# A change to a kernel

A Trainium2 kernel in Tile. Each change is traced through the code before it is run; then its result is given, and at the end why.

## The inputs

From the reference program:

~~~python
D_MODEL = 2048
BATCH = 1
SEQ = 256
DEPTH = 2
CHUNK = 64
MIX_A = D_MODEL
MIX_B = D_MODEL
MIX = MIX_A + MIX_B
H_A = 8
DV_A = MIX_A // H_A
DK_A = DV_A // 2
QK_A = H_A * DK_A
H_B = 8
DB = MIX_B // H_B
CONV_W = 4
LRU_C = 8.0
EPS = 1e-6
SEG_SIZES = [2 * QK_A, MIX_A, MIX_A, MIX_A, H_A, H_A, MIX_B, MIX_B]
SPLIT_AT = [int(s) for s in np.cumsum(SEG_SIZES)[:-1]]
N_IN = int(sum(SEG_SIZES))
kernel_name = "hymba_style_mlstm_rglru_trunk"
_drawn_inputs = setup_inputs
def setup_inputs(seed: int = 0) -> dict:
    key = jax.random.key(seed)
    ks = jax.random.split(key, 20)
    f32 = jnp.float32
    n = lambda k, shp: jax.random.normal(k, shp, f32)
    u_lam = jax.random.uniform(ks[13], (DEPTH, MIX_B), f32, 0.9, 0.999)
    s_lam = u_lam ** (1.0 / LRU_C)
    return {
        "x": n(ks[0], (BATCH, SEQ, D_MODEL)),
        "norm_g": 1.0 + 0.02 * n(ks[1], (DEPTH, D_MODEL)),
        "w_in": n(ks[2], (DEPTH, D_MODEL, N_IN)) * (D_MODEL ** -0.5),
        "i_bias": 0.1 * n(ks[3], (DEPTH, H_A)),
        "f_bias": jnp.linspace(3.0, 6.0, H_A, dtype=f32)[None, :] + 0.1 * n(ks[4], (DEPTH, H_A)),
        "qk_conv": n(ks[5], (DEPTH, CONV_W, 2 * QK_A)) * (CONV_W ** -0.5),
        "head_norm_g": 1.0 + 0.02 * n(ks[6], (DEPTH, MIX_A)),
        "lru_conv_w": n(ks[7], (DEPTH, CONV_W, MIX_B)) * (CONV_W ** -0.5),
        "lru_conv_b": 0.02 * n(ks[8], (DEPTH, MIX_B)),
        "w_a": n(ks[9], (DEPTH, H_B, DB, DB)) * (DB ** -0.5),
        "b_a": 0.02 * n(ks[10], (DEPTH, MIX_B)),
        "w_x": n(ks[11], (DEPTH, H_B, DB, DB)) * (DB ** -0.5),
        "b_x": 0.02 * n(ks[12], (DEPTH, MIX_B)),
        "lam": jnp.log(s_lam) - jnp.log1p(-s_lam),
        "w_out": n(ks[14], (DEPTH, MIX, D_MODEL)) * (MIX ** -0.5),
        "final_g": 1.0 + 0.02 * n(ks[15], (D_MODEL,)),
    }
def setup_inputs(seed=0):
    import zlib
    import numpy as np
    out = dict(_drawn_inputs(seed))
    spreads = {}
    factors = {'i_bias': 27.637, 'head_norm_g': 4.782, 'b_a': 64.0, 'b_x': 39.946, 'final_g': 7.561}
    for name, (base, spread) in spreads.items():
        noise = np.random.default_rng([zlib.crc32(name.encode()), seed]).standard_normal(out[name].shape)
        drawn = base * np.exp(spread * noise) if base else spread * noise
        out[name] = __import__('jax').numpy.asarray(drawn.astype(out[name].dtype))
    for name, factor in factors.items():
        out[name] = (out[name] * factor).astype(out[name].dtype)
    return out
~~~

## The kernel

This version passes the check below. Parts that the changes do not touch are left out, as marked.

~~~python
from collections import deque
from contextlib import ExitStack
import concourse.bass as bass
import concourse.tile as tile
from concourse import mybir
from concourse.masks import make_identity
from concourse._compat import with_exitstack
F32 = mybir.dt.float32
F32R = mybir.dt.float32r
AF = mybir.ActivationFunctionType
ALU = mybir.AluOpType
AX = mybir.AxisListType
PSUM = bass.MemoryType.PSUM
P = 128
D = 2048
T = 256
KT = D // P
DEPTH = 2
NH = 8
NG = 4
EPS = 1e-6
DK_SCALE = 128.0 ** -0.5
C_QK, C_V, C_O, C_Z, C_XB, C_ZB = 0, 2048, 4096, 6144, 8208, 10256
O_NG, O_HG, O_QKW, O_LW, O_LB, O_BA, O_BX, O_LAM, NPAR = 0, 16, 32, 96, 160, 176, 192, 208, 224
AHEAD = 3
def _plan():
    plan = []
    for l in range(DEPTH):
        for g in range(NG):
            mid = g if 0 < g < NG - 1 else None
            for n, kind in enumerate(("o", "v", "qk", "xb")):
                plan.append(("in", l, kind, g))
                if g > 0 and (n < 2 or mid):
                    plan.append(("out", l, g - 1, n))
            plan += [("in", l, "z", g), ("gate", l, g), ("in", l, "zb", g)]
        plan += [("out", l, NG - 2, 2), ("out", l, NG - 2, 3)]
        if l + 1 < DEPTH:
            plan += [("out", l, NG - 1, c) for c in range(4)]
        else:
            plan.append(("last", l, NG - 1))
    return plan
@with_exitstack
def tile_trunk(ctx, tc, x, xt, par, gw, gb, ws, final_g, out):
    nc = tc.nc
    V, S, G, PE = nc.vector, nc.scalar, nc.gpsimd, nc.tensor
    const = ctx.enter_context(tc.tile_pool(name="const", bufs=1))
    wraw = ctx.enter_context(tc.tile_pool(name="wraw", bufs=3))
    wsp = ctx.enter_context(tc.tile_pool(name="wsp", bufs=4))
    act = ctx.enter_context(tc.tile_pool(name="act", bufs=1))
    work = ctx.enter_context(tc.tile_pool(name="work", bufs=1))
    small = ctx.enter_context(tc.tile_pool(name="small", bufs=2))
    dram = ctx.enter_context(tc.tile_pool(name="dram", bufs=1, space=bass.MemoryType.DRAM))
    ps_main = ctx.enter_context(tc.tile_pool(name="ps_main", bufs=2, space=PSUM))
    ps_aux = ctx.enter_context(tc.tile_pool(name="ps_aux", bufs=4, space=PSUM))
    def aux(name):
        return ps_aux.tile([P, 512], F32, tag="aux", name=name)
    warm = const.tile([P, 1], F32, name="warm")
    V.memset(warm, 0.0)
    S.copy(out=warm, in_=warm)
    x_acc = act.tile([P, 2, D], F32, tag="xacc", name="x_acc")
# ... lines 61 to 63 left out
    pars = const.tile([P, DEPTH, NPAR], F32, name="pars")
    S.dma_start(out=pars[:, 0, 0:16], in_=par[:, 0:16])
    S.dma_start(out=pars[:, 0, 16:NPAR], in_=par[:, 16:NPAR])
    S.dma_start(out=pars[:, 1, :], in_=par[:, NPAR : 2 * NPAR])
    XTAGS = ("sA", "sC", "sD", "sE")
    def load_xt(c, b):
        if b == 0:
            xT_parts.append(work.tile([P, 4, T], F32, tag=XTAGS[c], name=f"xp{c}"))
# ... lines 72 to 84 left out
    gbs = const.tile([NH, DEPTH, 2], F32, name="gbs")
    gwr = [small.tile([P, KT, 16], F32, tag="gwr", name=f"gwr{l}") for l in range(DEPTH)]
    ident = const.tile([P, P], F32, name="ident")
    make_identity(nc, ident)
    ones = const.tile([P, P], F32, name="ones")
    G.memset(ones, 1.0)
    epst = const.tile([P, 1], F32, name="epst")
    G.memset(epst, EPS)
    gwp = const.tile([P, KT, 104], F32R, name="gwp")
    G.memset(gwp.bitcast(F32), 0.0)
    def tt_(o, a, b, op):
        return V.tensor_tensor(out=o, in0=a, in1=b, op=op)
    def stt(o, a, s, b, op0, op1):
        return V.scalar_tensor_tensor(out=o, in0=a, scalar=s, in1=b, op0=op0, op1=op1)
    def ts_(o, a, s1, op0, s2=None, op1=None):
        if s2 is None:
            return V.tensor_scalar(out=o, in0=a, scalar1=s1, scalar2=None, op0=op0)
        return V.tensor_scalar(out=o, in0=a, scalar1=s1, scalar2=s2, op0=op0, op1=op1)
    def log1p_exp_half(x_, tl):
        z = tl("z")
        stt(z, x_, -1.0, x_, ALU.mult, ALU.min)
        S.activation(out=z, in_=z, func=AF.Exp)
        d = tl("d")
        ts_(d, z, 2.0, ALU.add)
        V.reciprocal(out=d, in_=d)
# ... lines 110 to 113 left out
        p = d
        ts_(p, s2, 1.0 / 15, ALU.mult)
        for c in (13, 11, 9, 7, 5, 3):
            stt(p, p, 1.0 / c, s2, ALU.add, ALU.mult)
        stt(p, p, 1.0, s, ALU.add, ALU.mult)
        return p
    sp4 = const.tile([P, DEPTH, 16], F32, name="sp4")
    lam = pars[:, :, O_LAM : O_LAM + 16]
    def tl_lam(nm):
        return small.tile([P, DEPTH, 16], F32, tag=f"lam_{nm}", name=f"lam_{nm}", bufs=1)
    def lam_gen():
        ql = log1p_exp_half(lam, tl_lam)
        nl = tl_lam("n")
        ts_(nl, lam, -4.0, ALU.mult, 0.0, ALU.max)
        stt(sp4, ql, 8.0, nl, ALU.mult, ALU.add)
        yield 1.5
    bg = deque()
    def pump(budget):
        while bg and budget > 0:
            try:
                c = next(bg[0])
            except StopIteration:
                bg.popleft()
                continue
            if c is None:
                break
            budget -= c
    def require(key):
        while key not in st:
            try:
                next(bg[0])
            except StopIteration:
                bg.popleft()
    def drain():
        while bg:
            for _ in bg.popleft():
                pass
    halves = []
    st = {"nload": 0}
    def load_unit(n):
        raw = wraw.tile([P, 2048], F32, tag="raw", name="raw")
        u = st["nload"]
        st["nload"] += 1
        if n < 4:
            w = 512 if n == 0 else 1024
            for o in range(0, 2048, w):
                if o % 1024 == 0:
                    load_xt(n, o // 1024)
                nc.sync.dma_start(out=raw[:, o : o + w], in_=ws[u][:, o : o + w])
        else:
            nc.sync.dma_start(out=raw, in_=ws[u])
        return raw
    def add_unit(mms, before=None, after=None):
        box = {}
        for i in range(2):
            halves.append(dict(box=box, i=i, mm=mms[i], split=None,
                               before=before if i == 0 else None, after=after if i == 1 else None))
    def prepare(hf):
# ... lines 172 to 179 left out
        H = wsp.tile([P, 1024], F32R, tag="H", name="wH")
        L = wsp.tile([P, 1024], F32R, tag="L", name="wL")
# ... lines 182 to 186 left out
    def mm_a(acc, aH, aL, k0, first, last):
        def f(H, L):
            Hv = H.rearrange("p (k c) -> p k c", k=2)
            Lv = L.rearrange("p (k c) -> p k c", k=2)
            a_H, a_L, ps = aH(), aL(), acc()
            for k in range(2):
                kt = k0 + k
                for t in range(2):
                    tsl = slice(P * t, P * t + P)
                    s = first and k == 0
                    e = last and k == 1
                    PE.matmul(ps[:, t, :], a_H[:, kt, tsl], Hv[:, k, :], start=s, stop=False)
                    PE.matmul(ps[:, t, :], a_H[:, kt, tsl], Lv[:, k, :], start=False, stop=False)
                    PE.matmul(ps[:, t, :], a_L[:, kt, tsl], Hv[:, k, :], start=False, stop=e)
        return f
# ... lines 202 to 218 left out
    def chunk_in(l, kind, g, postfn, beforefn=None):
        def make_acc():
            box = {}
            def acc():
                if "t" not in box:
                    box["t"] = ps_main.tile([P, 2, 512], F32, tag="acc", name="acc")
                return box["t"]
            return acc
        if kind in ("qk", "xb", "zb"):
            for s_ in range(2):
                acc = make_acc()
                for u in range(2):
                    mms = [mm_b(acc, 8 * u + 4 * i, u == 0 and i == 0, u == 1 and i == 1) for i in range(2)]
                    add_unit(mms, after=(lambda acc=acc, s_=s_: postfn(acc(), s_)) if u == 1 else None)
        else:
            acc = make_acc()
            for u in range(4):
                mms = [mm_a(acc, lambda: st["x"][:, :, 0], lambda: st["x"][:, :, 1], 4 * u + 2 * i,
                            u == 0 and i == 0, u == 3 and i == 1) for i in range(2)]
                add_unit(mms, before=beforefn if u == 0 else None,
                         after=(lambda: postfn(acc())) if u == 3 else None)
    def bc(ap2, n):
        return ap2.unsqueeze(1).to_broadcast([P, n, T])
    def rms_stats():
        ss = st["ss"]
        ms = small.tile([P, 2], F32, tag="ms", name="ms")
        V.tensor_reduce(out=ms, in_=ss, axis=AX.X, op=ALU.add)
        rstd = small.tile([P, 2], F32, tag="rstd", name="rstd")
        S.activation(out=rstd, in_=ms, func=AF.Sqrt, bias=epst, scale=1.0 / D)
        V.reciprocal(out=rstd, in_=rstd)
        st["rstd"] = rstd
    def rms_bcast():
        rstd = st["rstd"]
        dg = work.tile([P, 2, P], F32, tag="sF", name="dg")
        for t in range(2):
            ts_(dg[:, t, :], ident, rstd[:, t : t + 1], ALU.mult)
        ps = aux("ps_rb")
        PE.matmul(ps[:, 0:T], ones, dg.rearrange("p t c -> p (t c)"), start=True, stop=True)
        rb = small.tile([P, T], F32, tag="rb", name="rb", bufs=1)
        V.tensor_copy(out=rb, in_=ps[:, 0:T])
        st["rb"] = rb
    def new_ss():
        st["ss"] = small.tile([P, 2, 4], F32, tag="ss", name="ss", bufs=1)
    def square_sum(c):
        for t in range(2):
            junk = work.tile([P, 512], F32, tag="sF", name="junk")
            S.activation(out=junk, in_=x_acc[:, t, 512 * c : 512 * c + 512], func=AF.Square,
                         accum_out=st["ss"][:, t, c : c + 1])
    def conv(padt, o, ct, wcol, l, bias, oc=None):
        oc = ct if oc is None else oc
        wv = pars[:, l, wcol : wcol + 4]
        if bias is None:
            S.activation(out=o[:, oc, :], in_=padt[:, ct, 0:T], func=AF.Copy, scale=wv[:, 0:1])
        else:
            S.activation(out=o[:, oc, :], in_=padt[:, ct, 0:T], func=AF.Identity, scale=wv[:, 0:1], bias=bias)
        for j in range(1, 4):
            stt(o[:, oc, :], padt[:, ct, j : j + T], wv[:, j : j + 1], o[:, oc, :], ALU.mult, ALU.add)
    def evac_b(o, acc):
        S.copy(out=o, in_=acc[:, :, 0:T])
        tt_(o, o, acc[:, :, T : 2 * T], ALU.add)
        tt_(o, o, bc(st["rb"], 2), ALU.mult)
    def evac_pad(acc):
        padt = work.tile([P, 2, 260], F32, tag="pad", name="padt", bufs=2)
        G.memset(padt[:, :, 0:3], 0.0)
        evac_b(padt[:, :, 3 : 3 + T], acc)
        return padt
    nG_d = [dram.tile([NH, T], F32, name=f"nG_d{l}") for l in range(DEPTH)]
    def gates(l):
        gr = gwr[l]
        for s in range(2):
            hs, ls = slice(32 * s, 32 * s + 8), slice(64 + 32 * s, 72 + 32 * s)
            S.copy(out=gwp[:, :, hs], in_=gr[:, :, 8 * s : 8 * s + 8])
            tt_(gwp[:, :, ls], gr[:, :, 8 * s : 8 * s + 8], gwp.bitcast(F32)[:, :, hs], ALU.subtract)
    def gates_mm(l):
        ps = aux("ps_g")
        o = ps[0:104, 0:T]
        for kt in range(KT):
            PE.matmul(o, gwp[:, kt, :], st["x"][:, kt, 0, :], start=kt == 0, stop=False)
            PE.matmul(o, gwp[:, kt, :], st["x"][:, kt, 1, :], start=False, stop=kt == KT - 1)
        st["ps_g"] = ps
    def gates_gen(l):
        ps, rb = st["ps_g"], st["rb"]
        def sc(nm):
            return small.tile([NH, T], F32, tag=f"sc_{nm}", name=f"sc_{nm}", bufs=1)
        gi, x_ = sc("i"), sc("f")
        t_ = sc("z")
        tt_(x_, ps[32:40, 0:T], rb[32:40, :], ALU.mult)
        tt_(t_, ps[96:104, 0:T], rb[96:104, :], ALU.mult)
        stt(x_, x_, gbs[:, l, 1:2], t_, ALU.add, ALU.add)
        t_ = sc("s")
        tt_(gi, ps[0:8, 0:T], rb[0:8, :], ALU.mult)
        tt_(t_, ps[64:72, 0:T], rb[64:72, :], ALU.mult)
        tt_(gi, gi, t_, ALU.add)
        yield 0.6
        q = log1p_exp_half(x_, sc)
        yield 4
        ts_(q, q, -2.0, ALU.mult)
        stt(x_, x_, 0.0, q, ALU.min, ALU.add)
        Fc = sc("z")
        V.tensor_tensor_scan(out=Fc, data0=ones[0:NH, 0:1].to_broadcast([NH, T]), data1=x_, initial=0.0, op0=ALU.mult, op1=ALU.add)
        sT = small.tile([64, T], F32, tag="sT", name="sT", bufs=1)
        G.memset(sT, 0.0)
        stt(sT[0:8, :], gi, gbs[:, l, 0:1], Fc, ALU.add, ALU.subtract)
        Gm = sc("s")
        V.tensor_tensor_scan(out=Gm, data0=sT[0:8, :], data1=sT[0:8, :], initial=0.0, op0=ALU.max, op1=ALU.max)
        stt(sT[32:40, :], Fc, -1.0, Gm, ALU.mult, ALU.subtract)
        nG = sc("d")
        ts_(nG, Gm, -1.0, ALU.mult)
        nc.gpsimd.dma_start(out=nG_d[l], in_=nG)
        st["sT"] = sT
        yield 3
    def gates_tr():
        sT = st["sT"]
        yield None
        yield None
        yield None
        pt = aux("ps_sT")
        for t in range(2):
            PE.transpose(out=pt[:, 64 * t : 64 * t + 64], in_=sT[:, P * t : P * t + P], identity=ident[0:64, 0:64])
        ptv = pt[:, 0:128].rearrange("p (t c) -> p t c", t=2)
        aT = small.tile([P, 2, NH], F32, tag="aT", name="aT", bufs=1)
        em = small.tile([P, 2, NH], F32, tag="em", name="em", bufs=1)
        V.tensor_copy(out=aT, in_=ptv[:, :, 0:8])
        S.activation(out=em, in_=ptv[:, :, 32:40], func=AF.Exp)
        st["aT"], st["em"] = aT, em
        yield 0.3
    def e_gen(l, g):
        nb = small.tile([P, 2, T], F32, tag="nb", name="nb", bufs=1)
        src = nG_d[l][2 * g : 2 * g + 2, :].rearrange("h t -> (h t)").partition_broadcast(P)
        nc.gpsimd.dma_start(out=nb.rearrange("p h t -> p (h t)"), in_=src)
        yield None
        yield None
        E = small.tile([P, 2, 384], F32, tag="E", name="E", bufs=1)
        aT = st["aT"]
        for h in range(2):
            S.activation(out=E[:, h, 0:256], in_=nb[:, h, :], func=AF.Exp, bias=aT[:, 0, 2 * g + h : 2 * g + h + 1])
            S.activation(out=E[:, h, 256:384], in_=nb[:, h, 128:256], func=AF.Exp,
                         bias=aT[:, 1, 2 * g + h : 2 * g + h + 1])
        for h in range(2):
            for o in (0, 256):
                G.affine_select(out=E[:, h, o : o + 128], in_=E[:, h, o : o + 128], pattern=[[1, 128]],
                                compare_op=ALU.is_ge, fill=0.0, base=0, channel_multiplier=-1)
        st["E", l, g] = E
        yield 0.1
    def mm3(o, aH, aL, bH, bL, first=True, last=True):
        PE.matmul(o, aH, bH, start=first, stop=False)
        PE.matmul(o, aH, bL, start=False, stop=False)
        PE.matmul(o, aL, bH, start=False, stop=last)
    def o_post(l, g, acc):
        so = work.tile([P, 2, 512], F32, tag="sA", name="so")
        rstd = st["rstd"]
        for t in range(2):
            S.activation(out=so[:, t, :], in_=acc[:, t, :], func=AF.Sigmoid, scale=rstd[:, t : t + 1])
        st["so"] = so
    def v_post(l, g, acc):
        vH = work.tile([P, 2, 2, 258], F32R, tag="sB", name="vH")
        vL = work.tile([P, 2, 2, 258], F32R, tag="sF", name="vL")
        rstd = st["rstd"]
        G.memset(vH.bitcast(F32)[:, :, :, 256:258], 1.0)
        G.memset(vL.bitcast(F32)[:, :, :, 256:258], 0.0)
        for t in range(2):
            av = acc[:, t, :].rearrange("p (h c) -> p h c", h=2)
            S.activation(out=vH[:, t, :, 0:256], in_=av, func=AF.Copy, scale=rstd[:, t : t + 1])
            stt(vL[:, t, :, 0:256], av, rstd[:, t : t + 1], vH.bitcast(F32)[:, t, :, 0:256], ALU.mult, ALU.subtract)
        st["v"] = (vH, vL)
        bg.append(e_gen(l, g))
    def qk_post(l, g, acc, h):
        padt = evac_pad(acc)
        def gen():
            qc = work.tile([P, 2, T], F32, tag="c4", name="qc", bufs=2)
            sg = work.tile([P, 2, T], F32, tag="sC", name="qsg")
            for ct in range(2):
                conv(padt, qc, ct, O_QKW + 4 * (8 * ct + 2 * g + h), l, None)
                yield 1.2
            S.activation(out=sg, in_=qc, func=AF.Sigmoid)
            tt_(qc, qc, sg, ALU.mult)
            yield 0.6
            q = work.tile([P, 2, 2, T], F32R, tag="xcs", name="qks")
            S.copy(out=q[:, :, 0, :], in_=qc)
            tt_(q[:, :, 1, :], qc, q.bitcast(F32)[:, :, 0, :], ALU.subtract)
            yield 0.6
            yield None
            E, em, so, (vH, vL) = st["E", l, g], st["em"], st["so"], st["v"]
            ps = aux("ps_S")
            for o_, ss_, ts__ in ((0, slice(0, 128), slice(0, 256)), (256, slice(128, 256), slice(128, 256))):
                mm3(ps[:, o_ : o_ + ts__.stop - ts__.start], q[:, 1, 0, ss_], q[:, 1, 1, ss_],
                    q[:, 0, 0, ts__], q[:, 0, 1, ts__])
            Pt = work.tile([P, 384], F32, tag="Pt", name="Pt")
            stt(Pt, ps[:, 0:384], DK_SCALE, E[:, h, :], ALU.mult, ALU.mult)
            PH = work.tile([P, 384], F32R, tag="sD", name="PH")
            PL = work.tile([P, 384], F32R, tag="sC", name="PL")
            S.copy(out=PH, in_=Pt)
            tt_(PL, Pt, PH.bitcast(F32), ALU.subtract)
            yield 1.0
            yield None
            yield None
            if h == 0:
                st["hh"] = work.tile([P, 2, 2, 256], F32, tag="sE", name="hh")
                st["mv"] = small.tile([P, 2, 2, 2], F32, tag="mv", name="mv", bufs=1)
            hh, mv = st["hh"], st["mv"]
            for t in range(2):
                pn = aux("ps_n")
                o = pn[:, 0:258]
                a = slice(P * t, P * t + P)
                mm3(o, PH[:, a], PL[:, a], vH[:, 0, h, :], vL[:, 0, h, :], last=t == 0)
                if t == 1:
                    mm3(o, PH[:, 256:384], PL[:, 256:384], vH[:, 1, h, :], vL[:, 1, h, :], first=False)
                dn = small.tile([P, 1], F32, tag="dn", name="dn")
                stt(dn, pn[:, 256:257], -1.0, em[:, t, 2 * g + h : 2 * g + h + 1], ALU.mult, ALU.max)
                tt_(dn, dn, pn[:, 256:257], ALU.max)
                V.reciprocal(out=dn, in_=dn)
                stt(hh[:, t, h, :], pn[:, 0:256], dn, so[:, t, 256 * h : 256 * h + 256], ALU.mult, ALU.mult)
                bs = small.tile([P, 6], F32, tag="bs", name="bs")
                V.bn_stats(out=bs, in_=hh[:, t, h, :])
                V.bn_aggr(out=mv[:, t, h, :], in_=bs)
                yield 1.1
            if h == 0:
                return
            sd = small.tile([P, 2, 2], F32, tag="sd", name="sd", bufs=1)
            S.activation(out=sd, in_=mv[:, :, :, 1], func=AF.Sqrt, bias=epst)
            V.reciprocal(out=sd, in_=sd)
            for hd in range(2):
                for t in range(2):
                    ts_(hh[:, t, hd, :], hh[:, t, hd, :], mv[:, t, hd, 0:1], ALU.subtract, sd[:, t, hd : hd + 1],
                        ALU.mult)
            st["hh", l, g] = hh
            yield 1.0
        bg.append(gen())
    def z_post(l, g, acc):
        rstd = st["rstd"]
        sz = work.tile([P, 2, 512], F32, tag="sC", name="sz")
        za = work.tile([P, 2, 512], F32, tag="sD", name="za")
        for t in range(2):
            S.activation(out=sz[:, t, :], in_=acc[:, t, :], func=AF.Sigmoid, scale=rstd[:, t : t + 1])
            stt(za[:, t, :], acc[:, t, :], rstd[:, t : t + 1], sz[:, t, :], ALU.mult, ALU.mult)
        yH = act.tile([P, 4, T], F32R, tag="yaH", name="yaH", bufs=2)
        yL = act.tile([P, 4, T], F32R, tag="yaL", name="yaL", bufs=2)
        st["ya", l, g] = (yH, yL)
        def gen():
            hh = st["hh", l, g]
            hf = hh.rearrange("p t h c -> p t (h c)")
            tt_(hf, hf, za, ALU.mult)
            yield 1.1
            yield None
            for b in range(2):
                pt = aux("ps_ty")
                for c in range(2):
                    ct = 2 * b + c
                    for t in range(2):
                        PE.transpose(out=pt[:, 256 * c + P * t : 256 * c + P * t + P],
                                     in_=hf[:, t, P * ct : P * ct + P], identity=ident)
                for c in range(2):
                    ct = 2 * b + c
                    hg = pars[:, l, O_HG + 4 * g + ct : O_HG + 4 * g + ct + 1]
                    src = pt[:, 256 * c : 256 * c + 256]
                    S.activation(out=yH[:, ct, :], in_=src, func=AF.Copy, scale=hg)
                    stt(yL[:, ct, :], src, hg, yH.bitcast(F32)[:, ct, :], ALU.mult, ALU.subtract)
                yield 0.8
        bg.append(gen())
    def xb_post(l, g, acc, s_):
        padt = evac_pad(acc)
        def gen():
            if s_ == 0:
                st["xcf"] = work.tile([P, 4, T], F32, tag="c4", name="xc", bufs=2)
                st["xcs"] = work.tile([P, 4, 2, T], F32R, tag="xcs", name="xcs")
            xc, xs = st["xcf"], st["xcs"]
            for ct in range(2):
                tix = 4 * g + 2 * s_ + ct
                conv(padt, xc, ct, O_LW + 4 * tix, l, pars[:, l, O_LB + tix : O_LB + tix + 1], oc=2 * s_ + ct)
                yield 1.2
            sl_ = slice(2 * s_, 2 * s_ + 2)
            S.copy(out=xs[:, sl_, 0, :], in_=xc[:, sl_, :])
            tt_(xs[:, sl_, 1, :], xc[:, sl_, :], xs.bitcast(F32)[:, sl_, 0, :], ALU.subtract)
            if s_ == 1:
                st["xc", l, g] = (xc, xs)
            yield 0.6
        bg.append(gen())
    def gate_half(l, g, which):
        def f(H, L):
# ... lines 498 to 500 left out
            o_t = work.tile([P, 4, T], F32, tag="sA" if which == 0 else "sB", name=f"gate{which}")
            for b in range(2):
                for j in range(2):
                    ps = aux("ps_gt")
                    jl = slice(P * j, P * j + P)
                    for i in range(2):
# ... lines 507 to 509 left out
                        PE.matmul(ps[:, T : 2 * T], Lv[:, ib, jl], xs[:, ib, 0, :], start=False, stop=i == 1,
                                  skip_group_check=True)
                    ct = 2 * b + j
                    off = (O_BA if which == 0 else O_BX) + 4 * g + ct
                    S.activation(out=o_t[:, ct, :], in_=ps[:, T : 2 * T], func=AF.Identity,
                                 bias=pars[:, l, off : off + 1])
                    tt_(o_t[:, ct, :], o_t[:, ct, :], ps[:, 0:T], ALU.add)
            S.activation(out=o_t, in_=o_t, func=AF.Sigmoid)
            st["gate", which] = o_t
        return f
    def gate_post(l, g):
        def gen():
            xc, _ = st["xc", l, g]
            r, ig = st["gate", 0], st["gate", 1]
            for ct in range(4):
                tix = 4 * g + ct
                S.activation(out=r[:, ct, :], in_=r[:, ct, :], func=AF.Tanh, scale=sp4[:, l, tix : tix + 1])
            Dt = work.tile([P, 4, T], F32, tag="sC", name="Dt")
            a = work.tile([P, 4, T], F32, tag="sD", name="a")
            yield 0
            tt_(ig, ig, xc, ALU.mult)
            yield 1.1
            ts_(Dt, r, 1.0, ALU.add)
            yield 0.6
            for ct in range(4):
                V.reciprocal(out=Dt[:, ct, :], in_=Dt[:, ct, :])
                yield 1.6
            S.activation(out=r, in_=r, func=AF.Sqrt, scale=4.0)
            ts_(a, Dt, 2.0, ALU.mult, -1.0, ALU.add)
            yield 0.6
            tt_(ig, ig, Dt, ALU.mult)
            yield 1.1
            tt_(ig, ig, r, ALU.mult)
            yield 1.1
            for ct in range(4):
                V.tensor_tensor_scan(out=xc[:, ct, :], data0=a[:, ct, :], data1=ig[:, ct, :], initial=0.0,
                                     op0=ALU.mult, op1=ALU.add)
                yield 0.6
        bg.append(gen())
    def zb_post(l, g, acc, s_):
        if s_ == 0:
            st["zb"] = work.tile([P, 4, T], F32, tag="sE", name="zb")
            yH = act.tile([P, 4, T], F32R, tag="ybH", name="ybH", bufs=2)
            yL = act.tile([P, 4, T], F32R, tag="ybL", name="ybL", bufs=2)
            st["yb", l, g] = (yH, yL)
        zb = st["zb"]
        yH, yL = st["yb", l, g]
        sl_ = slice(2 * s_, 2 * s_ + 2)
        evac_b(zb[:, sl_, :], acc)
        def gen():
            xc, _ = st["xc", l, g]
            sg = work.tile([P, 2, T], F32, tag="sF", name="zsg")
            S.activation(out=sg, in_=zb[:, sl_, :], func=AF.Sigmoid)
            tt_(sg, zb[:, sl_, :], sg, ALU.mult)
            yield 0.6
            tt_(zb[:, sl_, :], sg, xc[:, sl_, :], ALU.mult)
            yield 0.6
            S.copy(out=yH[:, sl_, :], in_=zb[:, sl_, :])
            tt_(yL[:, sl_, :], zb[:, sl_, :], yH.bitcast(F32)[:, sl_, :], ALU.subtract)
            yield 0.6
        bg.append(gen())
    def split_xT(l, c, src, kts):
        for j, kt in enumerate(kts):
            ng = pars[:, l, O_NG + kt : O_NG + kt + 1]
            xn = st["x_n"]
            S.activation(out=xn[:, kt, 0, :], in_=src[:, j, :], func=AF.Copy, scale=ng)
            stt(xn[:, kt, 1, :], src[:, j, :], ng, xn.bitcast(F32)[:, kt, 0, :], ALU.mult, ALU.subtract)
    def new_xT():
        st["x_n"] = act.tile([P, KT, 2, T], F32R, tag="x", name="x_s")
    def out_chunk(l, g, c):
        box = {}
        def acc():
            if "t" not in box:
                box["t"] = ps_main.tile([P, 2, 512], F32, tag="acc", name="acc")
            return box["t"]
        cs = slice(512 * c, 512 * c + 512)
        def postfn():
            ps = acc()
            if g == NG - 1 and c == 0:
                new_ss()
                new_xT()
            xs = x_acc[:, :, cs]
            tt_(xs, xs, ps, ALU.add)
            if g < NG - 1:
                return
            def gen():
                square_sum(c)
                yield None
                for b in range(2):
                    pt = aux("ps_tx")
                    for j in range(2):
                        for t in range(2):
                            PE.transpose(out=pt[:, 256 * j + P * t : 256 * j + P * t + P],
                                         in_=x_acc[:, t, 512 * c + 256 * b + P * j : 512 * c + 256 * b + P * j + P],
                                         identity=ident)
                    split_xT(l + 1, c, pt.rearrange("p (j t) -> p j t", j=2), (4 * c + 2 * b, 4 * c + 2 * b + 1))
                    yield 0.8
            bg.append(gen())
        for half_src in range(2):
            key = ("ya", l, g) if half_src == 0 else ("yb", l, g)
            mms = [mm_a(acc, (lambda k=key: st[k][0]), (lambda k=key: st[k][1]), 2 * i,
                        half_src == 0 and i == 0, half_src == 1 and i == 1) for i in range(2)]
            add_unit(mms, after=postfn if half_src == 1 else None)
    def layer_start(l):
        def first_before():
            drain()
            if l > 0:
                st["x"] = st["x_n"]
        return first_before
    def emit_in(l, kind, g):
        def first_gen(acc):
            while "x_in" not in st:
                yield None
            gates(l)
            rms_stats()
            o_post(l, g, acc)
            yield None
            yield None
            rms_bcast()
            yield None
            gates_mm(l)
            yield None
            yield from gates_gen(l)
            if l == 0:
                yield from lam_gen()
            yield from gates_tr()
        posts = {"o": o_post, "v": v_post, "qk": qk_post, "xb": xb_post, "z": z_post, "zb": zb_post}
        if kind == "o" and g == 0:
            chunk_in(l, kind, g, lambda a: bg.append(first_gen(a)), layer_start(l))
        else:
            chunk_in(l, kind, g, lambda a, *s_: posts[kind](l, g, a, *s_))
    def last_out(l, g):
        ov = out.rearrange("(tt p) c -> p tt c", p=P)
# ... lines 643 to 645 left out
        def load_fg():
            for i, tag in enumerate(("sA", "sC")):
                t_ = work.tile([P, 1024], F32, tag=tag, name=f"fg{i}")
                G.dma_start(out=t_, in_=final_g[1024 * i : 1024 * i + 1024].partition_broadcast(P))
                fg.append(t_)
        def acc(c, t):
            if (c, t) not in accs:
                if c < 2:
                    a = ps_main.tile([P, 2, 512], F32, tag="acc", name="acc")
                    accs[c, 0], accs[c, 1] = a[:, 0, :], a[:, 1, :]
                else:
                    accs[c, t] = aux("acc_x")
            return accs[c, t]
        def mms(kp, c, t, H, L):
            Hv = H.rearrange("p (k c) -> p k c", k=2)
            Lv = L.rearrange("p (k c) -> p k c", k=2)
            yH, yL = st["ya" if kp < 2 else "yb", l, g]
            o = acc(c, t)
            tsl = slice(P * t, P * t + P)
            for k in range(2):
                kt = 2 * (kp % 2) + k
                PE.matmul(o, yH[:, kt, tsl], Hv[:, k, :], start=kp == 0 and k == 0, stop=False)
                PE.matmul(o, yH[:, kt, tsl], Lv[:, k, :], start=False, stop=False)
                PE.matmul(o, yL[:, kt, tsl], Hv[:, k, :], start=False, stop=kp == 3 and k == 1)
        def add_in(c, t):
            xs = x_acc[:, t, 512 * c : 512 * c + 512]
            tt_(xs, xs, acc(c, t), ALU.add)
            junk = work.tile([P, 512], F32, tag="sF", name="junk")
# ... lines 674 to 676 left out
        def finish(t):
            ms = small.tile([P, 1], F32, tag="ms", name="ms")
            V.tensor_reduce(out=ms, in_=st["ss"][:, t, :], axis=AX.X, op=ALU.add)
            rs = small.tile([P, 1], F32, tag="rs", name="rs")
# ... lines 681 to 693 left out
        def half_fn(kp, c):
            def f(H, L):
                if kp == 0 and c == 0:
                    new_ss()
                    load_fg()
                if kp < 3:
                    for t in range(2):
                        mms(kp, c, t, H, L)
                    return
                kept.append((H, L))
                mms(3, c, 0, H, L)
                add_in(c, 0)
                if c == 3:
# ... lines 707 to 714 left out
        for kp in range(4):
# ... lines 716 to 731 left out
    for n, hf in enumerate(halves):
# ... lines 733 to 735 left out
        if hf["before"]:
            hf["before"]()
        hf["mm"](*hf["split"])
        hf["split"] = None
        if hf["after"]:
            hf["after"]()
        pump(1.3)
    drain()
def _units():
    sl = lambda a, n: slice(a, a + n)
    units = []
    def chunk(l, kind, g):
        if kind in ("qk", "xb", "zb"):
            for s in range(2):
                if kind == "qk":
                    cs = [sl(256 * g + 128 * s, 128), sl(1024 + 256 * g + 128 * s, 128)]
                else:
                    cs = [sl((C_XB if kind == "xb" else C_ZB) + 512 * g + 256 * s, 256)]
                for u in range(2):
                    units.append([("w_in", l, (sl(1024 * u + 512 * i, 512), cs)) for i in range(2)])
        else:
            cs = [sl({"v": C_V, "o": C_O, "z": C_Z}[kind] + 512 * g, 512)]
            for u in range(4):
                units.append([("w_in", l, (sl(512 * u + 256 * i, 256), cs)) for i in range(2)])
    def out(l, g, c):
        for src in range(2):
            units.append([("w_out", l, (sl(2048 * src + 512 * g + 256 * i, 256), [sl(512 * c, 512)]))
                          for i in range(2)])
    for item in _plan():
        if item[0] == "in":
            chunk(*item[1:])
        elif item[0] == "gate":
            _, l, g = item
            units.append([(w, l, sl(2 * g, 2)) for w in ("w_a", "w_x")])
        elif item[0] == "out":
            out(*item[1:])
        else:
            _, l, g = item
            for kp in range(4):
                rows = sl(2048 * (kp // 2) + 512 * g + 256 * (kp % 2), 256)
                for c in (0, 2):
                    units.append([("w_out", l, (rows, [sl(512 * (c + i), 512)])) for i in range(2)])
    return units
# ... lines 779 to 781 left out
    def cols(a):
        return a.reshape(DEPTH, KT, P).transpose(2, 0, 1)
    def taps(a):
        return a.reshape(DEPTH, 4, KT, P).transpose(3, 0, 2, 1).reshape(P, DEPTH, KT * 4)
# ... lines 786 to 804 left out
def kernel(**inputs):
# ... lines 806 to 812 left out
    for name, a in _layout(inputs).items():
        a = _np.ascontiguousarray(a)
        arrays[f"in_{name}_dram"] = a
        args.append(nc.dram_tensor(f"in_{name}_dram", a.shape, _mybir.dt.from_np(a.dtype), kind="ExternalInput").ap())
    args.append(nc.dram_tensor("out_0_dram", (T, D), _mybir.dt.from_np(_np.dtype("float32")), kind="ExternalOutput").ap())
# ... lines 818 to 822 left out
~~~

## The check

Each version is built for the chip and then run in the instruction-level simulator with its race detector on. The run must end, and the outputs must be finite and agree with the reference within bounds. A version can fail by a data race, a semaphore race, a deadlock, NaN or inf, wrong values, a read of memory that it has not written, or a refusal by the build. The simulator fills memory that was never written with NaN and refuses most reads of bytes that still belong to an earlier tile. Tile gives a tile its slot at its first write; tiles of one tag take their slots in the order in which the code first writes them, while other ready work may be reordered; a deadlock over slots is found when the kernel is built.

## Change 1, to the kernel above

~~~diff
--- before.py
+++ after.py
@@ -27,13 +27,12 @@
     plan = []
     for l in range(DEPTH):
         for g in range(NG):
-            mid = g if 0 < g < NG - 1 else None
-            for n, kind in enumerate(("o", "v", "qk", "xb")):
-                plan.append(("in", l, kind, g))
-                if g > 0 and (n < 2 or mid):
-                    plan.append(("out", l, g - 1, n))
-            plan += [("in", l, "z", g), ("gate", l, g), ("in", l, "zb", g)]
-        plan += [("out", l, NG - 2, 2), ("out", l, NG - 2, 3)]
+            fill = [("out", l, g - 1, c) for c in range(4)] if g > 0 else []
+            late = [("in", l, "zb", 0)]
+            plan += [("in", l, "o", g)] + (late if g == 1 else []) + [("in", l, "v", g), ("in", l, "qk", g)]
+            plan += fill[0:1] + [("in", l, "xb", g)] + fill[1:2] + [("in", l, "z", g), ("gate", l, g)]
+            if g > 0:
+                plan += fill[2:3] + [("in", l, "zb", g)] + fill[3:4]
         if l + 1 < DEPTH:
             plan += [("out", l, NG - 1, c) for c in range(4)]
         else:
@@ -118,6 +117,7 @@
         stt(p, p, 1.0, s, ALU.add, ALU.mult)
         return p
     sp4 = const.tile([P, DEPTH, 16], F32, name="sp4")
+    sp8 = const.tile([P, DEPTH, 16], F32, name="sp8")
     lam = pars[:, :, O_LAM : O_LAM + 16]
     def tl_lam(nm):
         return small.tile([P, DEPTH, 16], F32, tag=f"lam_{nm}", name=f"lam_{nm}", bufs=1)
@@ -126,10 +126,16 @@
         nl = tl_lam("n")
         ts_(nl, lam, -4.0, ALU.mult, 0.0, ALU.max)
         stt(sp4, ql, 8.0, nl, ALU.mult, ALU.add)
+        ts_(sp8, sp4, -2.0, ALU.mult)
         yield 1.5
+    def order(ins, prev):
+        tc.add_manual_dep(ins.ins, prev.ins.name,
+                          mybir.DependencyInfo(mybir.DependencyClass.NoSync, mybir.DependencyReason.DATA),
+                          reason="one table load for each group of functions")
     bg = deque()
     def pump(budget):
-        while bg and budget > 0:
+        st["credit"] = min(st["credit"] + budget, budget)
+        while bg and st["credit"] > 0:
             try:
                 c = next(bg[0])
             except StopIteration:
@@ -137,7 +143,7 @@
                 continue
             if c is None:
                 break
-            budget -= c
+            st["credit"] -= c
     def require(key):
         while key not in st:
             try:
@@ -149,7 +155,7 @@
             for _ in bg.popleft():
                 pass
     halves = []
-    st = {"nload": 0}
+    st = {"nload": 0, "credit": 0.0}
     def load_unit(n):
         raw = wraw.tile([P, 2048], F32, tag="raw", name="raw")
         u = st["nload"]
@@ -239,16 +245,16 @@
                          after=(lambda: postfn(acc())) if u == 3 else None)
     def bc(ap2, n):
         return ap2.unsqueeze(1).to_broadcast([P, n, T])
-    def rms_stats():
+    def rms_stats(l):
         ss = st["ss"]
         ms = small.tile([P, 2], F32, tag="ms", name="ms")
         V.tensor_reduce(out=ms, in_=ss, axis=AX.X, op=ALU.add)
         rstd = small.tile([P, 2], F32, tag="rstd", name="rstd")
         S.activation(out=rstd, in_=ms, func=AF.Sqrt, bias=epst, scale=1.0 / D)
         V.reciprocal(out=rstd, in_=rstd)
-        st["rstd"] = rstd
-    def rms_bcast():
-        rstd = st["rstd"]
+        st["rstd", l] = rstd
+    def rms_bcast(l):
+        rstd = st["rstd", l]
         dg = work.tile([P, 2, P], F32, tag="sF", name="dg")
         for t in range(2):
             ts_(dg[:, t, :], ident, rstd[:, t : t + 1], ALU.mult)
@@ -256,7 +262,7 @@
         PE.matmul(ps[:, 0:T], ones, dg.rearrange("p t c -> p (t c)"), start=True, stop=True)
         rb = small.tile([P, T], F32, tag="rb", name="rb", bufs=1)
         V.tensor_copy(out=rb, in_=ps[:, 0:T])
-        st["rb"] = rb
+        st["rb", l] = rb
     def new_ss():
         st["ss"] = small.tile([P, 2, 4], F32, tag="ss", name="ss", bufs=1)
     def square_sum(c):
@@ -273,14 +279,16 @@
             S.activation(out=o[:, oc, :], in_=padt[:, ct, 0:T], func=AF.Identity, scale=wv[:, 0:1], bias=bias)
         for j in range(1, 4):
             stt(o[:, oc, :], padt[:, ct, j : j + T], wv[:, j : j + 1], o[:, oc, :], ALU.mult, ALU.add)
-    def evac_b(o, acc):
+    def evac_b(l, o, acc):
+        require(("rb", l))
         S.copy(out=o, in_=acc[:, :, 0:T])
         tt_(o, o, acc[:, :, T : 2 * T], ALU.add)
-        tt_(o, o, bc(st["rb"], 2), ALU.mult)
-    def evac_pad(acc):
+        tt_(o, o, bc(st["rb", l], 2), ALU.mult)
+        st["credit"] -= 1.2
+    def evac_pad(l, acc):
         padt = work.tile([P, 2, 260], F32, tag="pad", name="padt", bufs=2)
         G.memset(padt[:, :, 0:3], 0.0)
-        evac_b(padt[:, :, 3 : 3 + T], acc)
+        evac_b(l, padt[:, :, 3 : 3 + T], acc)
         return padt
     nG_d = [dram.tile([NH, T], F32, name=f"nG_d{l}") for l in range(DEPTH)]
     def gates(l):
@@ -297,7 +305,7 @@
             PE.matmul(o, gwp[:, kt, :], st["x"][:, kt, 1, :], start=False, stop=kt == KT - 1)
         st["ps_g"] = ps
     def gates_gen(l):
-        ps, rb = st["ps_g"], st["rb"]
+        ps, rb = st["ps_g"], st["rb", l]
         def sc(nm):
             return small.tile([NH, T], F32, tag=f"sc_{nm}", name=f"sc_{nm}", bufs=1)
         gi, x_ = sc("i"), sc("f")
@@ -327,8 +335,9 @@
         nc.gpsimd.dma_start(out=nG_d[l], in_=nG)
         st["sT"] = sT
         yield 3
-    def gates_tr():
+    def gates_tr(l):
         sT = st["sT"]
+        yield None
         yield None
         yield None
         yield None
@@ -340,7 +349,7 @@
         em = small.tile([P, 2, NH], F32, tag="em", name="em", bufs=1)
         V.tensor_copy(out=aT, in_=ptv[:, :, 0:8])
         S.activation(out=em, in_=ptv[:, :, 32:40], func=AF.Exp)
-        st["aT"], st["em"] = aT, em
+        st["aT", l], st["em", l] = aT, em
         yield 0.3
     def e_gen(l, g):
         nb = small.tile([P, 2, T], F32, tag="nb", name="nb", bufs=1)
@@ -349,11 +358,13 @@
         yield None
         yield None
         E = small.tile([P, 2, 384], F32, tag="E", name="E", bufs=1)
-        aT = st["aT"]
+        aT = st["aT", l]
         for h in range(2):
-            S.activation(out=E[:, h, 0:256], in_=nb[:, h, :], func=AF.Exp, bias=aT[:, 0, 2 * g + h : 2 * g + h + 1])
-            S.activation(out=E[:, h, 256:384], in_=nb[:, h, 128:256], func=AF.Exp,
-                         bias=aT[:, 1, 2 * g + h : 2 * g + h + 1])
+            hd = 2 * g + h
+            ts_(E[:, h, 0:256], nb[:, h, :], aT[:, 0, hd : hd + 1], ALU.add, 0.0, ALU.min)
+            ts_(E[:, h, 256:384], nb[:, h, 128:256], aT[:, 1, hd : hd + 1], ALU.add, 0.0, ALU.min)
+        yield 0.7
+        S.activation(out=E, in_=E, func=AF.Exp)
         for h in range(2):
             for o in (0, 256):
                 G.affine_select(out=E[:, h, o : o + 128], in_=E[:, h, o : o + 128], pattern=[[1, 128]],
@@ -365,25 +376,29 @@
         PE.matmul(o, aH, bL, start=False, stop=False)
         PE.matmul(o, aL, bH, start=False, stop=last)
     def o_post(l, g, acc):
+        if g > 0:
+            require(("lru", l, g - 1))
         so = work.tile([P, 2, 512], F32, tag="sA", name="so")
-        rstd = st["rstd"]
+        require(("rstd", l))
+        rstd = st["rstd", l]
         for t in range(2):
             S.activation(out=so[:, t, :], in_=acc[:, t, :], func=AF.Sigmoid, scale=rstd[:, t : t + 1])
-        st["so"] = so
+        st["so", l, g] = so
     def v_post(l, g, acc):
         vH = work.tile([P, 2, 2, 258], F32R, tag="sB", name="vH")
         vL = work.tile([P, 2, 2, 258], F32R, tag="sF", name="vL")
-        rstd = st["rstd"]
+        require(("rstd", l))
+        rstd = st["rstd", l]
         G.memset(vH.bitcast(F32)[:, :, :, 256:258], 1.0)
         G.memset(vL.bitcast(F32)[:, :, :, 256:258], 0.0)
         for t in range(2):
             av = acc[:, t, :].rearrange("p (h c) -> p h c", h=2)
             S.activation(out=vH[:, t, :, 0:256], in_=av, func=AF.Copy, scale=rstd[:, t : t + 1])
             stt(vL[:, t, :, 0:256], av, rstd[:, t : t + 1], vH.bitcast(F32)[:, t, :, 0:256], ALU.mult, ALU.subtract)
-        st["v"] = (vH, vL)
+        st["v", l, g] = (vH, vL)
         bg.append(e_gen(l, g))
     def qk_post(l, g, acc, h):
-        padt = evac_pad(acc)
+        padt = evac_pad(l, acc)
         def gen():
             qc = work.tile([P, 2, T], F32, tag="c4", name="qc", bufs=2)
             sg = work.tile([P, 2, T], F32, tag="sC", name="qsg")
@@ -398,7 +413,9 @@
             tt_(q[:, :, 1, :], qc, q.bitcast(F32)[:, :, 0, :], ALU.subtract)
             yield 0.6
             yield None
-            E, em, so, (vH, vL) = st["E", l, g], st["em"], st["so"], st["v"]
+            yield None
+            yield None
+            E, em, so, (vH, vL) = st["E", l, g], st["em", l], st["so", l, g], st["v", l, g]
             ps = aux("ps_S")
             for o_, ss_, ts__ in ((0, slice(0, 128), slice(0, 256)), (256, slice(128, 256), slice(128, 256))):
                 mm3(ps[:, o_ : o_ + ts__.stop - ts__.start], q[:, 1, 0, ss_], q[:, 1, 1, ss_],
@@ -412,10 +429,11 @@
             yield 1.0
             yield None
             yield None
+            yield None
             if h == 0:
-                st["hh"] = work.tile([P, 2, 2, 256], F32, tag="sE", name="hh")
-                st["mv"] = small.tile([P, 2, 2, 2], F32, tag="mv", name="mv", bufs=1)
-            hh, mv = st["hh"], st["mv"]
+                st["hh", l, g] = work.tile([P, 2, 2, 256], F32, tag="sE", name="hh")
+                st["mv", l, g] = small.tile([P, 2, 2, 2], F32, tag="mv", name="mv", bufs=1)
+            hh, mv = st["hh", l, g], st["mv", l, g]
             for t in range(2):
                 pn = aux("ps_n")
                 o = pn[:, 0:258]
@@ -441,11 +459,13 @@
                 for t in range(2):
                     ts_(hh[:, t, hd, :], hh[:, t, hd, :], mv[:, t, hd, 0:1], ALU.subtract, sd[:, t, hd : hd + 1],
                         ALU.mult)
-            st["hh", l, g] = hh
+            st["hn", l, g] = hh
             yield 1.0
         bg.append(gen())
     def z_post(l, g, acc):
-        rstd = st["rstd"]
+        require(("hn", l, g))
+        require(("rstd", l))
+        rstd = st["rstd", l]
         sz = work.tile([P, 2, 512], F32, tag="sC", name="sz")
         za = work.tile([P, 2, 512], F32, tag="sD", name="za")
         for t in range(2):
@@ -455,10 +475,12 @@
         yL = act.tile([P, 4, T], F32R, tag="yaL", name="yaL", bufs=2)
         st["ya", l, g] = (yH, yL)
         def gen():
-            hh = st["hh", l, g]
+            hh = st["hn", l, g]
             hf = hh.rearrange("p t h c -> p t (h c)")
             tt_(hf, hf, za, ALU.mult)
             yield 1.1
+            yield None
+            yield None
             yield None
             for b in range(2):
                 pt = aux("ps_ty")
@@ -474,14 +496,15 @@
                     S.activation(out=yH[:, ct, :], in_=src, func=AF.Copy, scale=hg)
                     stt(yL[:, ct, :], src, hg, yH.bitcast(F32)[:, ct, :], ALU.mult, ALU.subtract)
                 yield 0.8
+            st["yT", l, g] = True
         bg.append(gen())
     def xb_post(l, g, acc, s_):
-        padt = evac_pad(acc)
+        padt = evac_pad(l, acc)
         def gen():
             if s_ == 0:
-                st["xcf"] = work.tile([P, 4, T], F32, tag="c4", name="xc", bufs=2)
-                st["xcs"] = work.tile([P, 4, 2, T], F32R, tag="xcs", name="xcs")
-            xc, xs = st["xcf"], st["xcs"]
+                st["xcf", l, g] = work.tile([P, 4, T], F32, tag="c4", name="xc", bufs=2)
+                st["xcs", l, g] = work.tile([P, 4, 2, T], F32R, tag="xcs", name="xcs")
+            xc, xs = st["xcf", l, g], st["xcs", l, g]
             for ct in range(2):
                 tix = 4 * g + 2 * s_ + ct
                 conv(padt, xc, ct, O_LW + 4 * tix, l, pars[:, l, O_LB + tix : O_LB + tix + 1], oc=2 * s_ + ct)
@@ -514,30 +537,39 @@
                     S.activation(out=o_t[:, ct, :], in_=ps[:, T : 2 * T], func=AF.Identity,
                                  bias=pars[:, l, off : off + 1])
                     tt_(o_t[:, ct, :], o_t[:, ct, :], ps[:, 0:T], ALU.add)
-            S.activation(out=o_t, in_=o_t, func=AF.Sigmoid)
+            st["sig"] = S.activation(out=o_t, in_=o_t, func=AF.Sigmoid)
             st["gate", which] = o_t
         return f
     def gate_post(l, g):
         def gen():
             xc, _ = st["xc", l, g]
             r, ig = st["gate", 0], st["gate", 1]
+            Dt = work.tile([P, 4, T], F32, tag="sC", name="Dt")
+            for ct in range(4):
+                tix = 4 * g + ct
+                e = S.activation(out=Dt[:, ct, :], in_=r[:, ct, :], func=AF.Exp, scale=sp8[:, l, tix : tix + 1])
+                order(e, st["sig"])
+                if ct % 2:
+                    yield 0.7
             for ct in range(4):
                 tix = 4 * g + ct
                 S.activation(out=r[:, ct, :], in_=r[:, ct, :], func=AF.Tanh, scale=sp4[:, l, tix : tix + 1])
-            Dt = work.tile([P, 4, T], F32, tag="sC", name="Dt")
+                if ct % 2:
+                    yield 0.7
             a = work.tile([P, 4, T], F32, tag="sD", name="a")
             yield 0
             tt_(ig, ig, xc, ALU.mult)
             yield 1.1
-            ts_(Dt, r, 1.0, ALU.add)
+            ts_(Dt, Dt, 0.5, ALU.mult, 0.5, ALU.add)
             yield 0.6
-            for ct in range(4):
-                V.reciprocal(out=Dt[:, ct, :], in_=Dt[:, ct, :])
-                yield 1.6
+            stt(a, r, 1.0, Dt, ALU.add, ALU.mult)
+            yield 1.1
+            stt(Dt, a, 2.0, Dt, ALU.subtract, ALU.mult)
+            yield 1.1
             S.activation(out=r, in_=r, func=AF.Sqrt, scale=4.0)
-            ts_(a, Dt, 2.0, ALU.mult, -1.0, ALU.add)
+            ts_(a, Dt, -2.0, ALU.mult, -1.0, ALU.add)
             yield 0.6
-            tt_(ig, ig, Dt, ALU.mult)
+            stt(ig, ig, -1.0, Dt, ALU.mult, ALU.mult)
             yield 1.1
             tt_(ig, ig, r, ALU.mult)
             yield 1.1
@@ -545,17 +577,19 @@
                 V.tensor_tensor_scan(out=xc[:, ct, :], data0=a[:, ct, :], data1=ig[:, ct, :], initial=0.0,
                                      op0=ALU.mult, op1=ALU.add)
                 yield 0.6
+            st["lru", l, g] = True
         bg.append(gen())
     def zb_post(l, g, acc, s_):
         if s_ == 0:
-            st["zb"] = work.tile([P, 4, T], F32, tag="sE", name="zb")
+            require(("yT", l, g))
+            st["zb", l, g] = work.tile([P, 4, T], F32, tag="sE", name="zb")
             yH = act.tile([P, 4, T], F32R, tag="ybH", name="ybH", bufs=2)
             yL = act.tile([P, 4, T], F32R, tag="ybL", name="ybL", bufs=2)
             st["yb", l, g] = (yH, yL)
-        zb = st["zb"]
+        zb = st["zb", l, g]
         yH, yL = st["yb", l, g]
         sl_ = slice(2 * s_, 2 * s_ + 2)
-        evac_b(zb[:, sl_, :], acc)
+        evac_b(l, zb[:, sl_, :], acc)
         def gen():
             xc, _ = st["xc", l, g]
             sg = work.tile([P, 2, T], F32, tag="sF", name="zsg")
@@ -566,6 +600,8 @@
             yield 0.6
             S.copy(out=yH[:, sl_, :], in_=zb[:, sl_, :])
             tt_(yL[:, sl_, :], zb[:, sl_, :], yH.bitcast(F32)[:, sl_, :], ALU.subtract)
+            if s_ == 1:
+                st["ybT", l, g] = True
             yield 0.6
         bg.append(gen())
     def split_xT(l, c, src, kts):
@@ -590,6 +626,7 @@
                 new_xT()
             xs = x_acc[:, :, cs]
             tt_(xs, xs, ps, ALU.add)
+            st["credit"] -= 1.1
             if g < NG - 1:
                 return
             def gen():
@@ -609,7 +646,8 @@
             key = ("ya", l, g) if half_src == 0 else ("yb", l, g)
             mms = [mm_a(acc, (lambda k=key: st[k][0]), (lambda k=key: st[k][1]), 2 * i,
                         half_src == 0 and i == 0, half_src == 1 and i == 1) for i in range(2)]
-            add_unit(mms, after=postfn if half_src == 1 else None)
+            ready = ("ybT" if half_src else "yT", l, g)
+            add_unit(mms, before=lambda k=ready: require(k), after=postfn if half_src == 1 else None)
     def layer_start(l):
         def first_before():
             drain()
@@ -621,18 +659,18 @@
             while "x_in" not in st:
                 yield None
             gates(l)
-            rms_stats()
+            rms_stats(l)
             o_post(l, g, acc)
             yield None
             yield None
-            rms_bcast()
+            rms_bcast(l)
             yield None
             gates_mm(l)
             yield None
             yield from gates_gen(l)
             if l == 0:
                 yield from lam_gen()
-            yield from gates_tr()
+            yield from gates_tr(l)
         posts = {"o": o_post, "v": v_post, "qk": qk_post, "xb": xb_post, "z": z_post, "zb": zb_post}
         if kind == "o" and g == 0:
             chunk_in(l, kind, g, lambda a: bg.append(first_gen(a)), layer_start(l))
@@ -696,6 +734,7 @@
                 if kp == 0 and c == 0:
                     new_ss()
                     load_fg()
+                require(("yT" if kp < 2 else "ybT", l, g))
                 if kp < 3:
                     for t in range(2):
                         mms(kp, c, t, H, L)
@@ -739,7 +778,7 @@
         hf["split"] = None
         if hf["after"]:
             hf["after"]()
-        pump(1.3)
+        pump(1.0 if len(bg) <= 1 else 1.9)
     drain()
 def _units():
     sl = lambda a, n: slice(a, a + n)
~~~

### Trace

1. The hunks, in order.
- `_plan`: `zb` of group 0 moves behind `o` of group 1; the four `out` chunks of g-1 are spread over group g.
- `sp8` [128,2,16] is added and written in `lam_gen`; `order` adds a manual edge.
- `pump` keeps a debt in `st["credit"]`, and its last-line budget becomes 1.0 or 1.9.
- `rstd`, `rb`, `aT`, `em`, `so`, `v`, `hh`, `mv`, `xcf`, `xcs`, `zb` get keys with l or (l,g).
- `evac_b`, `o_post`, `v_post`, `z_post`, `zb_post`, `out_chunk` and `half_fn` gain `require` calls; several `yield None` are added.
- `e_gen`: the bias moves to VectorE and a clamp is added there, then one Exp on `E`.
- `gate_post`: the reciprocal becomes Exp plus one Newton step on tags sC, sD.

2. Does the plan still cover all units once? For g=1, `fill` gives out(0,0..3); g=2 and g=3 give out(1) and out(2); out(3) or `last` follows. `zb` 0 appears at g==1 only, and 1, 2, 3 under `if g > 0`. `_units` iterates the same `_plan`, so weight order and use agree.

3. Can a `require` empty `bg` and raise, or re-enter a running generator? `lru` (l,g-1) is set by the gate generator, appended before `o` of g. `hn` comes from the h=1 generator, appended before z; `yT` from z's; `ybT` from the second zb's; `rb` and `rstd` from `first_gen`. The inner call is `o_post` from `first_gen` with g=0: `rms_stats(l)` has just set `("rstd", l)`, so that loop runs zero times. No other generator calls a function that requires.

4. Tag sF: vL (foreground), dg, junk and zsg (background). Could v_post(1) write vL before zb0's generators write zsg? Then zsg would wait for vL's readers in qk1. Counting: o_post(1) requires lru(0), so `bg` is empty or just exhausted. zb0 s=0 takes 4 halves; credit 1.0 - 1.2 = -0.2, `pump(1.0)` gives 0.8, steps 0.6 and 0.6 run, credit -0.4. The next half gives 0.6 and the third step runs. s=1 behaves alike, its third step falling in v1's first half. v1 has 8 halves before v_post, so zsg comes first.

5. The same question for later groups: o_post(g+1) runs everything through lru(g), leaving at most two zb generators worth 3.6, with 8 halves to go. These also finish first. For dg in layer 1, `drain()` runs before o; credit climbs to 1.0 over eight halves. After the append three pumps reach `rms_bcast`, while v_post is eight halves on. In layer 0 each pump steps a None as before; the setting of `x_in` is in left-out lines, and v's position there is unchanged.

6. Tag sE: hh(0), zb(0), hh(1), zb(1). zb(0) is first written after `require(("yT",0,0))`, so every reader of hh(0) is emitted; hh(1) belongs to a generator queued behind zb0's. Tag c4 with two slots: qc00, qc01, xc0, qc10, qc11. qc10 replaces qc01; qc11 replaces xc0, whose last readers are the zb0 generators earlier in FIFO order. Closed by the FIFO queue.

7. Tags sA and sB: so(1) follows lru(0), so all of r's readers are emitted; vH(1) comes later still. Tags sC and sD: z_post requires hn, so qsg, PL and PH of this group are in the code before sz and za. Then Dt waits on sz, read in the foreground, and a on za, read in the z generator ahead of gate_post. No backward dependence.

8. ya and yb have two slots. ya(2) reuses ya(0) at z2, after out(0,3) at the end of g=1. yb(2) comes later again. For `x`, new_xT follows every `in` of layer 0.

9. `load_fg` takes sA and sC before its `require`. Could Dt of group 3 be written later than fg1? Between gate3 and `last` stand 4 + 8 + 4 halves, and zb_post already forces yT. gate_post is then at the head of `bg`, and Dt is its first write, with more than four further pumps. Dt precedes fg1; fg0 merely waits for r's readers, which do not depend on it.

10. `e_gen`: `E[:, h, 0:256]` and `256:384` are both written for h=0,1 before the whole-tile Exp, so nothing unwritten is read. The scalars are [P,1] fp32 slices of aT. For s <= t the exponent a_s - G_t is at most 0 because G is a running maximum, so min 0 changes only entries `affine_select` zeroes.

11. The gate algebra: with u = sp4·r and th = tanh u, sp8 = -2·sp4 gives Exp = exp(-2u), and 0.5·that + 0.5 = 1/(1+th). Then a = (th+1)·Dt, about 1, and Dt = (a-2)·Dt = -1/(1+th) refined. a = -2·Dt - 1 = (1-th)/(1+th); ig·(-1)·Dt is positive again. All four Exps read r before the Tanhs overwrite it, and `stt(a, r, ...)` precedes the Sqrt on r. The Trainium skill measures Exp at up to 165 ULP, about 2e-5, which Newton squares away.

12. `sp8` is written in layer 0's `first_gen`, ahead of every gate_post in FIFO. `order`: Exp is tied behind `st["sig"]`, the second gate's sigmoid, on the same ScalarE. That sigmoid depends on nothing gate_post makes, so neither direction of the edge closes a cycle. `st["sig"]` is not replaced before lru(g).

13. Renamed keys: the printed readers all follow the new names. `gate_half` lines 498 to 500 are left out; they receive (l, g), and `st["xc", l, g]` is still set. aux PSUM tiles keep FIFO use, with ps_g read by `gates_gen` ahead of all later generators. padt keeps two slots; its third write may wait on a later-coded conv, but that conv needs only padt and c4.

14. Nothing found reaches a failure. The riskiest new access is zsg on sF so close before v1; the carried credit count in step 4 closes it, along with `require(("lru", l, g - 1))`. What remains is the left-out lines and the builder's acceptance of the manual edge. The forecast is that the version passes.

Verdict before the run: it passes the check (chance of passing: 83 in 100).

### Result

The version passed the check.

## Why change 1 passed

A near version deadlocked:

~~~text
DeadlockException: Deadlock detected!
Tile padt_2264 (needed by I-2265, InstMemset from kernel.py::290) is waiting for a slot of tag 'pad' of pool 'work' (bufs=2); all of that tag's slots are held by padt_1942, padt_2047.
Tile PH_1203 (needed by I-1205, InstTensorCopy from kernel.py::423) is waiting for a slot of tag 'sD' of pool 'work' (bufs=1); all of that tag's slots are held by za_1183.
Tile nb_4894 (needed by I-4895, InstDMACopy from kernel.py::357) is waiting for a slot of tag 'nb' (without tag= or offset=, a tile's tag is its name) of pool 'small' (bufs=1); all of that tag's slots are held by nb_3370.
[cut]
~~~

From that version to this one (the hunks that bear on the fault; 8 others are left out):

~~~diff
--- before.py
+++ after.py
@@ -460,4 +464,5 @@
         bg.append(gen())
     def z_post(l, g, acc):
+        require(("hn", l, g))
         require(("rstd", l))
         rstd = st["rstd", l]
@@ -765,5 +779,5 @@
         if hf["after"]:
             hf["after"]()
-        pump(1.3)
+        pump(1.0 if len(bg) <= 1 else 1.9)
     drain()
 def _units():
~~~

The tightest place is tag `sD` of pool `work`, which has one slot. `PH` takes it in the qk generator and `za` takes it in `z_post`'s foreground code. Tile gives slots in code order, so `za` must be first written after the last `PH` of its group.

In the near version nothing forced that. The message names the pair: `PH_1203` waits for `sD`, "held by za_1183". `za` is freed only after `tt_(hf, hf, za, ALU.mult)`, and `hf` is the normalised `hh`, which needs that same `PH`. This closes a cycle. The `padt_2264` and `nb_4894` entries are likely downstream, and the rest is cut.

In this version `require(("hn", l, g))` at the head of `z_post` steps `bg` until the h == 1 generator has set `st["hn", l, g]`, so every `PH` and `PL` of the group comes before `sz` and `za`.

The original kernel wrote `za` without such a line. It was protected only by pacing: each `pump(1.3)` started with a full budget and discarded overshoot. The change carries debt in `st["credit"]`, charges 1.2 and 1.1 for foreground work and adds `yield None`. At a budget of 1.3 the generators likely fell behind; here it is 1.9 when more than one is queued.

The rule is slot at first write, from the stated Tile rules and the message. A deadlock found at build reaches no chip.

The trace in hindsight. The forecast was right. Step 7 decided it: "z_post requires hn, so qsg, PL and PH of this group are in the code before sz and za" is exactly what the near run lacked. Step 3 supports it by showing that the generator setting `hn` is queued before z.

Recounted: the zsg credit (0.8, two steps of 0.6, -0.4, then 0.6), the three pumps to `rms_bcast`, and the 4 + 8 + 4 halves all agree with the code. No step that the verdict rests on is false. Step 4 lists `junk` on `sF` as background only, but `add_in` in `last_out` also writes a `junk` in foreground code; there the `require` of `ybT` in `half_fn` has already put every `zsg` of the group before it.

Step 14 names zsg on `sF` as riskiest, while the near run broke at `sD`.

Steps 5 and 13 touch left-out lines (`x_in`, `gate_half`). The pass settles for the simulator both those and the builder's acceptance of the manual edge.

To carry over. When a change slows or re-budgets deferred generators that share single-slot tags with foreground code, check for each foreground first write that something in the code, not pacing, has already emitted the earlier tiles that its release depends on.
